# Joint value projection for differential head pairs 1 and 2, with the order of the gate projections rearranged around it

A Trainium2 kernel in Tile, reviewed for correctness before it was run.

## The reference

~~~python
import math
import jax, jax.numpy as jnp
from jax import lax
import numpy as np
D_MODEL = 2048
BATCH = 1
SEQ = 512
DEPTH = 1
CHUNK = 64
PLE_DIM = 256
D_MIX = D_MODEL
RET_WIDTH = D_MIX // 2
DIFF_WIDTH = D_MIX - RET_WIDTH
RET_HEADS = 8
RET_DV = RET_WIDTH // RET_HEADS
RET_DK = RET_DV // 2
DIFF_HEADS = 8
DIFF_DV = DIFF_WIDTH // DIFF_HEADS
DIFF_DH = DIFF_DV // 2
Q_BLOCK = 128
ROPE_BASE = 10000.0
EPS = 1e-6
RET_Q_COLS = RET_HEADS * RET_DK
RET_K_COLS = RET_HEADS * RET_DK
RET_V_COLS = RET_WIDTH
RET_G_COLS = RET_WIDTH
DIFF_Q_COLS = DIFF_HEADS * 2 * DIFF_DH
DIFF_K_COLS = DIFF_HEADS * 2 * DIFF_DH
DIFF_V_COLS = DIFF_WIDTH
DIFF_G_COLS = DIFF_WIDTH
D_IN = RET_Q_COLS + RET_K_COLS + RET_V_COLS + RET_G_COLS + DIFF_Q_COLS + DIFF_K_COLS + DIFF_V_COLS + DIFF_G_COLS
kernel_name = 'hybrid_retention_diffattn_layer'
F32 = jnp.float32
def rmsnorm(t, g):
    tf = t.astype(F32)
    out = tf * lax.rsqrt(jnp.mean(tf * tf, axis=-1, keepdims=True) + EPS) * g.astype(F32)
    return out.astype(t.dtype)
def rope(t, cos, sin):
    half = t.shape[-1] // 2
    t1, t2 = t[..., :half], t[..., half:]
    c = cos[None, :, None, :]
    s = sin[None, :, None, :]
    return jnp.concatenate([t1 * c - t2 * s, t1 * s + t2 * c], axis=-1)
def retention(q, k, v):
    b, s = q.shape[:2]
    n = s // CHUNK
    log_g = jnp.log1p(-jnp.exp2(-5.0 - jnp.arange(RET_HEADS, dtype=F32)))
    idx = jnp.arange(CHUNK, dtype=F32)
    d_intra = jnp.exp(jnp.abs(idx[:, None] - idx[None, :])[None] * log_g[:, None, None])
    xi = jnp.exp((idx + 1.0)[None, :] * log_g[:, None])
    zeta = jnp.exp((CHUNK - 1.0 - idx)[None, :] * log_g[:, None])
    g_chunk = jnp.exp(CHUNK * log_g)
    qc = q.astype(F32).reshape(b, n, CHUNK, RET_HEADS, RET_DK)
    kc = k.astype(F32).reshape(b, n, CHUNK, RET_HEADS, RET_DK)
    vc = v.astype(F32).reshape(b, n, CHUNK, RET_HEADS, RET_DV)
    scores = jnp.einsum('bnihd,bnjhd->bnhij', qc, kc) * d_intra
    intra = jnp.einsum('bnhij,bnjhe->bnihe', scores, vc)
    kv = jnp.einsum('bnjhd,bnjhe,hj->nbhde', kc, vc, zeta)
    def step(state, kv_n):
        return state * g_chunk[None, :, None, None] + kv_n, state
    _, r_prev = lax.scan(step, jnp.zeros((b, RET_HEADS, RET_DK, RET_DV), F32), kv)
    cross = jnp.einsum('bnihd,nbhde->bnihe', qc, r_prev) * xi.T[None, None, :, :, None]
    return (intra + cross).reshape(b, s, RET_HEADS, RET_DV)
def diff_attention(q, k, v, lam):
    b, s = q.shape[:2]
    nb = s // Q_BLOCK
    scale = DIFF_DH ** -0.5
    key_chunk = jnp.arange(s) // CHUNK
    kf = k.astype(F32)
    vf = v.astype(F32)
    qb = (q.astype(F32) * scale).reshape(b, nb, Q_BLOCK, DIFF_HEADS, 2, DIFF_DH).transpose(1, 0, 2, 3, 4, 5)
    def block(args):
        q_blk, blk = args
        q_chunk = (blk * Q_BLOCK + jnp.arange(Q_BLOCK)) // CHUNK
        mask = key_chunk[None, :] <= q_chunk[:, None]
        sc = jnp.einsum('bqhcd,bkhcd->bhcqk', q_blk, kf)
        sc = jnp.where(mask, sc, -jnp.inf)
        pr = jax.nn.softmax(sc, axis=-1)
        attn = pr[:, :, 0] - lam * pr[:, :, 1]
        return jnp.einsum('bhqk,bkhe->bqhe', attn, vf)
    out = lax.map(block, (qb, jnp.arange(nb)))
    return out.transpose(1, 0, 2, 3, 4).reshape(b, s, DIFF_HEADS, DIFF_DV)
def setup_inputs(seed: int = 0) -> dict:
    key = jax.random.key(seed)
    ks = jax.random.split(key, 20)
    nrm = lambda k_, shape: jax.random.normal(k_, shape, F32)
    return {
        'x': nrm(ks[0], (BATCH, SEQ, D_MODEL)),
        'p': nrm(ks[1], (DEPTH, BATCH, SEQ, PLE_DIM)),
        'attn_norm': 1.0 + 0.01 * nrm(ks[2], (DEPTH, D_MODEL)),
        'w_in': nrm(ks[3], (DEPTH, D_MODEL, D_IN)) * D_MODEL ** -0.5,
        'ret_gn': 1.0 + 0.01 * nrm(ks[4], (DEPTH, RET_WIDTH)),
        'diff_qn': 1.0 + 0.01 * nrm(ks[5], (DEPTH, DIFF_DH)),
        'diff_kn': 1.0 + 0.01 * nrm(ks[6], (DEPTH, DIFF_DH)),
        'diff_lq1': 0.1 * nrm(ks[7], (DEPTH, DIFF_DH)),
        'diff_lk1': 0.1 * nrm(ks[8], (DEPTH, DIFF_DH)),
        'diff_lq2': 0.1 * nrm(ks[9], (DEPTH, DIFF_DH)),
        'diff_lk2': 0.1 * nrm(ks[10], (DEPTH, DIFF_DH)),
        'diff_subln': 1.0 + 0.01 * nrm(ks[11], (DEPTH, DIFF_DV)),
        'w_out': nrm(ks[12], (DEPTH, D_MIX, D_MODEL)) * D_MIX ** -0.5,
        'ple_norm': 1.0 + 0.01 * nrm(ks[13], (DEPTH, D_MODEL)),
        'w_ple_gate': nrm(ks[14], (DEPTH, D_MODEL, D_MODEL)) * D_MODEL ** -0.5,
        'w_ple_proj': nrm(ks[15], (DEPTH, PLE_DIM, D_MODEL)) * PLE_DIM ** -0.5,
    }
def reference(x, p, attn_norm, w_in, ret_gn, diff_qn, diff_kn, diff_lq1, diff_lk1, diff_lq2, diff_lk2, diff_subln, w_out, ple_norm, w_ple_gate, w_ple_proj):
    b, s, _ = x.shape
    pos = jnp.arange(s, dtype=F32)
    inv_freq = ROPE_BASE ** (-jnp.arange(RET_DK // 2, dtype=F32) / (RET_DK // 2))
    ang = pos[:, None] * inv_freq[None, :]
    cos, sin = jnp.cos(ang), jnp.sin(ang)
    o1 = RET_Q_COLS
    o2 = o1 + RET_K_COLS
    o3 = o2 + RET_V_COLS
    o4 = o3 + RET_G_COLS
    o5 = o4 + DIFF_Q_COLS
    o6 = o5 + DIFF_K_COLS
    o7 = o6 + DIFF_V_COLS
    h = x
    for i in range(DEPTH):
        u = rmsnorm(h, attn_norm[i])
        z = u @ w_in[i]
        rq, rk, rv, rg, dq, dk, dv, dg = jnp.split(z, [o1, o2, o3, o4, o5, o6, o7], axis=-1)
        rq = rope(rq.reshape(b, s, RET_HEADS, RET_DK).astype(F32), cos, sin)
        rk = rope(rk.reshape(b, s, RET_HEADS, RET_DK).astype(F32), cos, sin) * RET_DK ** -0.5
        ro = retention(rq, rk, rv.reshape(b, s, RET_HEADS, RET_DV))
        ro = rmsnorm(ro, ret_gn[i].reshape(RET_HEADS, RET_DV)).reshape(b, s, RET_WIDTH)
        ro = ro * jax.nn.silu(rg.astype(F32))
        lam_init = 0.8 - 0.6 * math.exp(-0.3 * i)
        lam = (jnp.exp(jnp.sum(diff_lq1[i].astype(F32) * diff_lk1[i].astype(F32)))
               - jnp.exp(jnp.sum(diff_lq2[i].astype(F32) * diff_lk2[i].astype(F32))) + lam_init)
        dq = rmsnorm(dq.reshape(b, s, DIFF_HEADS, 2, DIFF_DH), diff_qn[i])
        dk = rmsnorm(dk.reshape(b, s, DIFF_HEADS, 2, DIFF_DH), diff_kn[i])
        do = diff_attention(dq, dk, dv.reshape(b, s, DIFF_HEADS, DIFF_DV), lam)
        do = rmsnorm(do, diff_subln[i]) * (1.0 - lam_init)
        do = do.reshape(b, s, DIFF_WIDTH) * jax.nn.silu(dg.astype(F32))
        mixed = jnp.concatenate([ro, do], axis=-1).astype(h.dtype)
        h = h + mixed @ w_out[i]
        gate = jax.nn.sigmoid(rmsnorm(h, ple_norm[i]) @ w_ple_gate[i])
        h = h + gate * (p[i] @ w_ple_proj[i])
    return h
_first_inputs = setup_inputs
def setup_inputs(seed=0):
    import zlib
    import numpy as np
    out = dict(_first_inputs(seed))
    spreads = {}
    factors = {'attn_norm': 6.205,
     'ret_gn': 59.335,
     'diff_qn': 8.0,
     'diff_kn': 8.0,
     'diff_lq1': 29.584,
     'diff_lk1': 46.096,
     'diff_lq2': 29.401,
     'diff_lk2': 44.706,
     'diff_subln': 64.0,
     'ple_norm': 64.0,
     'p': 2.668,
     'w_ple_gate': 4.004,
     'w_ple_proj': 2.668}
    for name, (base, spread) in spreads.items():
        noise = np.random.default_rng([zlib.crc32(name.encode()), seed]).standard_normal(out[name].shape)
        drawn = base * np.exp(spread * noise) if base else spread * noise
        out[name] = __import__('jax').numpy.asarray(drawn.astype(out[name].dtype))
    for name, factor in factors.items():
        out[name] = (out[name] * factor).astype(out[name].dtype)
    return out
_narrow_inputs = setup_inputs
def setup_inputs(seed=0):
    out = dict(_narrow_inputs(seed))
    wider = {'attn_norm': 3.03, 'ret_gn': 6.46, 'ple_norm': 12.0, 'w_ple_gate': 3.29}
    for name, times in wider.items():
        mean = out[name].mean()
        out[name] = (mean + times * (out[name] - mean)).astype(out[name].dtype)
    return out
_drawn_inputs = setup_inputs
def setup_inputs(seed=0):
    import zlib
    import numpy as np
    out = dict(_drawn_inputs(seed))
    spreads = {}
    factors = {}
    for name, (base, spread) in spreads.items():
        noise = np.random.default_rng([zlib.crc32(name.encode()), seed]).standard_normal(out[name].shape)
        drawn = base * np.exp(spread * noise) if base else spread * noise
        out[name] = __import__('jax').numpy.asarray(drawn.astype(out[name].dtype))
    for name, factor in factors.items():
        out[name] = (out[name] * factor).astype(out[name].dtype)
    return out
~~~

## The kernel before

This version passed the check below.

~~~python
from collections import defaultdict
from contextlib import ExitStack
from functools import partial
import numpy as np
import concourse.bass as bass
import concourse.tile as tile
from concourse import mybir
from concourse.masks import make_identity
from concourse._compat import with_exitstack
F32 = mybir.dt.float32
F32R = mybir.dt.float32r
AF = mybir.ActivationFunctionType
ALU = mybir.AluOpType
AX = mybir.AxisListType
P = 128
S = 512
D = 2048
KB = D // P
EPS = 1e-6
CW = 256
OFF_RQ, OFF_RK, OFF_RV, OFF_RG = 0, 512, 1024, 2048
OFF_DQ, OFF_DK, OFF_DV, OFF_DG = 3072, 4096, 5120, 6144
NEG = -1.0e30
AHEAD = 600
WARM = 8
SCORES = ((7, 11, 15, 19), (9, 13, 17, 21))
TURNS = ((10, 14, 18, 22), (12, 16, 20, 24))
VALUES = (25, 29)
NORMS = (28, 32)
QK = (4, 6)
RET = (0, 2, 2, 5, 7, 4, 3)
NORM_SET = "natural_log_exp_and_others"
def f(ap):
    return ap.bitcast(F32)
@with_exitstack
def tile_layer(
    ctx: ExitStack,
    tc: tile.TileContext,
    xT: bass.AP,
    pT: bass.AP,
    w_in: bass.AP,
    w_out: bass.AP,
    w_gate: bass.AP,
    w_proj: bass.AP,
    cols: bass.AP,
    lams: bass.AP,
    cosT: bass.AP,
    sinT: bass.AP,
    decay: bass.AP,
    outT: bass.AP,
):
    nc = tc.nc
    PSUM = bass.MemoryType.PSUM
    const = ctx.enter_context(tc.tile_pool(name="const", bufs=1))
    upool = ctx.enter_context(tc.tile_pool(name="upool", bufs=1))
    wpool = ctx.enter_context(tc.tile_pool(name="wpool", bufs=4))
    onp = ctx.enter_context(tc.tile_pool(name="onp", bufs=1))
    tmp = ctx.enter_context(tc.tile_pool(name="tmp", bufs=2))
    small = ctx.enter_context(tc.tile_pool(name="small", bufs=4))
    ps = ctx.enter_context(tc.tile_pool(name="ps", bufs=1, space=PSUM))
    def bank(tag, bufs, name):
        return ps.tile([P, S], F32, tag=tag, name=name, bufs=bufs)
    nc.scalar.preload_act_table_set(NORM_SET)
    ident = const.tile([P, P], F32, name="ident")
    make_identity(nc, ident)
    ones = const.tile([P, P], F32R, name="ones")
    nc.vector.memset(f(ones), 1.0)
    bd = const.tile([P, P], F32R, name="bd")
    nc.vector.memset(f(bd), 0.0)
    nc.vector.memset(f(bd)[0:64, 0:64], 1.0)
    nc.vector.memset(f(bd)[64:128, 64:128], 1.0)
    ct = const.tile([P, 43], F32, name="ct")
    nc.sync.dma_start(ct, cols)
    g_attn, g_ple, g_ret = ct[:, 0:16], ct[:, 16:32], ct[:, 32:40]
    g_dk = ct[:, 41:42]
    eps1 = const.tile([P, 1], F32, name="eps1")
    nc.vector.memset(eps1, EPS)
    eps2 = const.tile([P, 1], F32, name="eps2")
    nc.vector.memset(eps2, 2 * EPS)
    g_dq = const.tile([P, 1], F32, name="g_dq")
    nc.vector.tensor_scalar(g_dq, ct[:, 40:41], 0.125, None, ALU.mult)
    g_sub = const.tile([P, 1], F32, name="g_sub")
    nc.vector.tensor_scalar(g_sub, ct[:, 42:43], 0.8, None, ALU.mult)
    def split(hi, lo, src, gain=None):
        if gain is None:
            nc.scalar.activation(hi, src, AF.Copy)
            nc.vector.tensor_tensor(lo, src, f(hi), ALU.subtract)
        else:
            nc.scalar.activation(hi, src, AF.Copy, scale=gain)
            nc.vector.scalar_tensor_tensor(lo, src, gain, f(hi), ALU.mult, ALU.subtract)
    def mm3(out, ah, al, bh, bl, start, stop):
        nc.tensor.matmul(out, lhsT=ah, rhs=bh, start=start, stop=False, skip_group_check=True)
        nc.tensor.matmul(out, lhsT=ah, rhs=bl, start=False, stop=False, skip_group_check=True)
        nc.tensor.matmul(out, lhsT=al, rhs=bh, start=False, stop=stop, skip_group_check=True)
    def wchunk(wd, n0, nk, name):
        wv = wd.rearrange("(kb p) n -> p kb n", p=P)
        for k0 in range(0, nk, 4):
            kn = min(4, nk - k0)
            with tc.high_priority(offset=AHEAD):
                raw = wpool.tile([P, 4, CW], F32, tag="wraw", name=f"wr_{name}_{k0}", bufs=2)
                nc.sync.dma_start(raw[:, :kn, :], wv[:, k0:k0 + kn, n0:n0 + CW])
            for s in range(0, kn, 2):
                with tc.high_priority(offset=AHEAD):
                    wh = wpool.tile([P, 2, CW], F32R, tag="whi", name=f"wh_{name}_{k0 + s}")
                    wl = wpool.tile([P, 2, CW], F32R, tag="wlo", name=f"wl_{name}_{k0 + s}")
                    split(wh, wl, raw[:, s:s + 2, :])
                yield k0 + s, wh, wl
    def fm_products(acc, k, nk, wh, wl, mh, ml):
        for j in range(2):
            c = slice(j * P, (j + 1) * P)
            mm3(acc[j], wh[:, c], wl[:, c], mh[k], ml[k], k == 0, k == nk - 1)
    u_hi, u_lo = [], []
    def v_products(acc, k, wh, wl):
        for t in range(4):
            c = slice(t * P, (t + 1) * P)
            o = acc[t // 2][:, (t % 2) * CW:(t % 2 + 1) * CW]
            mm3(o, u_hi[k][:, c], u_lo[k][:, c], wh, wl, k == 0 and t % 2 == 0, k == KB - 1)
    agenda = defaultdict(list)
    clock = [0]
    def after(n, *todo):
        agenda[clock[0] + n].extend(todo)
    def tick():
        clock[0] += 1
        for step in agenda.pop(clock[0], ()):
            step()
    def run(job):
        for _ in job:
            tick()
    def flush():
        while agenda:
            tick()
    def proj_fm(wd, n0, nk, mh, ml, name, done, tag=("acc", 4)):
        acc = [bank(*tag, f"acc_{name}_{j}") for j in range(2)]
        for k0, wh, wl in wchunk(wd, n0, nk, name):
            for s in range(2):
                fm_products(acc, k0 + s, nk, wh[:, s, :], wl[:, s, :], mh, ml)
            if k0 + 2 < nk:
                yield
        done(acc)
        yield
    def proj_v(n0, name, done, tag=("acc", 4)):
        acc = [bank(*tag, f"acc_{name}_{j}") for j in range(2)]
        for k0, wh, wl in wchunk(w_in, n0, KB, name):
            for s in range(2):
                v_products(acc, k0 + s, wh[:, s, :], wl[:, s, :])
            if k0 + 2 < KB:
                yield
        done(acc)
        yield
    rcol = const.tile([P, 4], F32, name="rcol")
    R1 = const.tile([P, S], F32, name="R1")
    def split_v(acc, pool, name):
        vh = pool.tile([P, 4, CW], F32R, tag="vh", name=f"vh_{name}")
        vl = pool.tile([P, 4, CW], F32R, tag="vl", name=f"vl_{name}")
        for t in range(4):
            o = acc[t // 2][:, (t % 2) * CW:(t % 2 + 1) * CW]
            split(vh[:, t, :], vl[:, t, :], o, rcol[:, t:t + 1])
        return vh, vl
    def rsqrt(y, z, ss, scale):
        nc.scalar.activation(y, ss, AF.Ln, scale=scale)
        nc.scalar.activation(y, y, AF.Exp, scale=-0.5)
        nc.scalar.activation(z, y, AF.Square)
        nc.vector.scalar_tensor_tensor(z, ss, -0.5 * scale, z, ALU.mult, ALU.mult)
    def row_norm(ssum):
        def rms_inv(out, src, a, y, z):
            nc.vector.tensor_scalar(a, src, 1.0 / D, EPS, ALU.mult, ALU.add)
            rsqrt(y, z, a, 1.0)
            nc.vector.scalar_tensor_tensor(out, z, 1.5, y, ALU.add, ALU.mult)
        sh = tmp.tile([P, S], F32R, tag="hi", name="s1h", bufs=1)
        sl = tmp.tile([P, S], F32R, tag="lo", name="s1l", bufs=1)
        split(sh, sl, ssum)
        pc = bank("tp", 1, "rc_ps")
        for t in range(4):
            c = slice(t * P, (t + 1) * P)
            nc.tensor.matmul(pc[:, 2 * t:2 * t + 2], lhsT=sh[:, c], rhs=ones[:, 0:2],
                             start=True, stop=False, skip_group_check=True)
            nc.tensor.matmul(pc[:, 2 * t:2 * t + 2], lhsT=sl[:, c], rhs=ones[:, 0:2],
                             start=False, stop=True, skip_group_check=True)
        pr = bank("o", 1, "r1_ps")
        nc.tensor.matmul(pr, lhsT=ones, rhs=sh, start=True, stop=False)
        nc.tensor.matmul(pr, lhsT=ones, rhs=sl, start=False, stop=True)
        rms_inv(rcol, pc[:, 0:8].rearrange("p (t two) -> p t two", two=2)[:, :, 0],
                *(small.tile([P, 4], F32, tag="sts", name=f"rc{i}") for i in range(3)))
        rms_inv(R1, pr, tmp.tile([P, S], F32, tag="t0", name="r1a"),
                tmp.tile([P, S], F32, tag="y", name="r1y", bufs=1),
                tmp.tile([P, S], F32, tag="sq", name="r1z"))
    def squares(src, eps, name, pool=tmp):
        sq = pool.tile([P, S], F32, tag="sq", name=f"sq_{name}", bufs=2)
        nc.scalar.activation(sq, src, AF.Square)
        sh = pool.tile([P, S], F32R, tag="hi", name=f"sqh_{name}", bufs=1)
        sl = pool.tile([P, S], F32R, tag="lo", name=f"sql_{name}", bufs=1)
        nc.scalar.activation(sh, sq, AF.Identity, bias=eps)
        nc.vector.scalar_tensor_tensor(sl, sq, eps, f(sh), ALU.add, ALU.subtract)
        return sq, sh, sl
    def squares2(src, eps2, name, pool):
        lo, hi = slice(0, 64), slice(64, P)
        sq = pool.tile([P, S], F32, tag="sq", name=f"sq_{name}", bufs=2)
        s2 = pool.tile([P, S], F32R, tag="hi", name=f"sqh_{name}", bufs=1)
        sb = pool.tile([P, S], F32, tag="sqb", name=f"sqb_{name}", bufs=1)
        nc.scalar.activation(sq[lo], src[lo], AF.Square)
        nc.scalar.activation(sb[lo], src[hi], AF.Square)
        nc.vector.tensor_tensor(sq[lo], sq[lo], sb[lo], ALU.add)
        nc.scalar.activation(s2[lo], sq[lo], AF.Identity, bias=eps2[lo])
        nc.vector.scalar_tensor_tensor(s2[hi], sq[lo], eps2[lo], f(s2)[lo], ALU.add, ALU.subtract)
        return sq, s2, None
    def normed(t, sq, sel, width, tag, name, cut=None):
        z, sh, sl = sq
        ss = bank(tag, 1, f"ss_{name}")
        nc.tensor.matmul(ss, lhsT=sel, rhs=sh, start=True, stop=sl is None)
        if sl is not None:
            nc.tensor.matmul(ss, lhsT=sel, rhs=sl, start=False, stop=True)
        y = tmp.tile([P, S], F32, tag="y", name=f"y_{name}", bufs=1)
        rsqrt(y, z, ss, 1.0 / width)
        if cut is not None:
            nc.vector.scalar_tensor_tensor(y, ss, cut, y, ALU.is_lt, ALU.mult)
        nc.vector.tensor_tensor(t, t, y, ALU.mult)
        nc.vector.scalar_tensor_tensor(t, z, 1.5, t, ALU.add, ALU.mult)
    with ExitStack() as st:
        xp = st.enter_context(tc.tile_pool(name="xp", bufs=1))
        ssum = xp.tile([P, S], F32, name="ssum")
        warm = bank("tp", 1, "warm")
        wide = xp.tile([P, S], F32R, name="wide")
        nc.vector.memset(f(wide), 1.0)
        for _ in range(WARM):
            nc.tensor.matmul(warm, lhsT=wide[:, :P], rhs=wide, start=True, stop=True)
        start = [[bank(*tag, f"acc_{name}0_{j}") for j in range(2)]
                 for tag, name in ((("acc", 4), "dv"), (("sc", 2), "dq"))]
        for k in range(KB):
            xt = xp.tile([P, S], F32, tag=f"xt{k}", name=f"xt{k}")
            nc.sync.dma_start(xt, xT[k * P:(k + 1) * P, :])
            if k % 2 == 0:
                raw, wh, wl = ([wpool.tile([P, 2, CW], dt, tag=tag, name=f"{tag}{i}_{k}", bufs=n)
                                for i in range(2)] for tag, dt, n in
                               (("wraw", F32, 2), ("whi", F32R, 4), ("wlo", F32R, 4)))
            for i, off in enumerate((OFF_DV, OFF_DQ)):
                nc.sync.dma_start(raw[i][:, k % 2, :], w_in[k * P:(k + 1) * P, off:off + CW])
            uh = upool.tile([P, S], F32R, tag=f"uh{k}", name=f"uh{k}")
            ul = upool.tile([P, S], F32R, tag=f"ul{k}", name=f"ul{k}")
            split(uh, ul, xt, g_attn[:, k:k + 1])
            u_hi.append(uh)
            u_lo.append(ul)
            for i in range(2):
                split(wh[i][:, k % 2, :], wl[i][:, k % 2, :], raw[i][:, k % 2, :])
            v_products(start[0], k, wh[0][:, k % 2, :], wl[0][:, k % 2, :])
            fm_products(start[1], k, KB, wh[1][:, k % 2, :], wl[1][:, k % 2, :], u_hi, u_lo)
            sq = ssum if k == 0 else tmp.tile([P, S], F32, tag="sq", name=f"xsq{k}")
            nc.scalar.activation(sq, xt, AF.Square)
            if k:
                nc.vector.tensor_tensor(ssum, ssum, sq, ALU.add)
        row_norm(ssum)
    lt = const.tile([P, 4, 64], F32, name="lt")
    nc.sync.dma_start(lt, lams)
    lsum = const.tile([P, 2], F32, name="lsum")
    lpr = const.tile([P, 2, 64], F32, name="lpr")
    nc.vector.tensor_tensor(lpr[:, 0, :], lt[:, 0, :], lt[:, 1, :], ALU.mult)
    nc.vector.tensor_tensor(lpr[:, 1, :], lt[:, 2, :], lt[:, 3, :], ALU.mult)
    nc.vector.tensor_reduce(lsum, lpr, AX.X, ALU.add)
    lexp = const.tile([P, 2], F32, name="lexp")
    nc.scalar.activation(lexp, lsum, AF.Exp)
    lam = const.tile([P, 1], F32, name="lam")
    nc.vector.tensor_tensor(lam, lexp[:, 0:1], lexp[:, 1:2], ALU.subtract)
    nc.vector.tensor_scalar(lam, lam, 0.2, None, ALU.add)
    coef = const.tile([P, 2], F32, name="coef")
    labs = const.tile([P, 1], F32, name="labs")
    nc.vector.scalar_tensor_tensor(labs, lam, -1.0, lam, ALU.mult, ALU.max)
    nc.vector.tensor_scalar(labs, labs, 1.0, None, ALU.max)
    nc.vector.reciprocal(coef[:, 0:1], labs)
    nc.vector.scalar_tensor_tensor(coef[:, 1:2], lam, -1.0, coef[:, 0:1], ALU.mult, ALU.mult)
    eps_d = const.tile([P, 1], F32, name="eps_d")
    nc.vector.tensor_scalar(eps_d, coef[:, 0:1], coef[:, 0:1], EPS, ALU.mult, ALU.mult)
    nc.vector.tensor_scalar(eps_d, eps_d, 2.0**-62, 2.0, ALU.max, ALU.mult)
    thr = const.tile([P, 1], F32, name="thr")
    nc.vector.tensor_scalar(thr, coef[:, 0:1], 0.5, 2.0**64, ALU.min, ALU.mult)
    nc.vector.tensor_scalar(thr, thr, thr, None, ALU.mult)
    def silus(acc, out, back):
        for j in range(2):
            nc.vector.tensor_tensor(out[j], acc[j], R1, ALU.mult)
        for j in range(2):
            ins = nc.scalar.activation(out[j], out[j], AF.Silu)
        if back:
            with tc.issue_after(ins.ins):
                nc.scalar.preload_act_table_set(NORM_SET)
    on_d = [onp.tile([P, S], F32, tag=f"ond{h}", name=f"ond{h}") for h in range(8)]
    A0, A1 = slice(0, 64), slice(64, 128)
    with ExitStack() as st:
        dp = st.enter_context(tc.tile_pool(name="dp", bufs=2))
        kz = [[dp.tile([P, S], F32R, tag=f"kz{j}{i}", name=f"kz{j}{i}", bufs=1) for i in range(2)]
              for j in range(2)]
        for pair in kz:
            for i, oth in enumerate((A1, A0)):
                nc.vector.memset(f(pair[i])[oth], 0.0)
        def stack_q(t, h):
            qa = dp.tile([P, S], F32R, tag="qa", name=f"qa{h}")
            qb = dp.tile([P, S], F32R, tag="qb", name=f"qb{h}")
            nc.scalar.activation(qa[A0], t[A0], AF.Copy, scale=g_dq[A0])
            nc.scalar.activation(qb[A1], t[A1], AF.Copy, scale=g_dq[A1])
            nc.vector.scalar_tensor_tensor(qa[A1], t[A0], g_dq[A0], f(qa)[A0], ALU.mult, ALU.subtract)
            nc.vector.scalar_tensor_tensor(qb[A0], t[A1], g_dq[A1], f(qb)[A1], ALU.mult, ALU.subtract)
            return qa, qb
        def stack_k(t, h):
            k0 = dp.tile([P, S], F32R, tag="k0", name=f"k0{h}")
            k1 = dp.tile([P, S], F32R, tag="k1", name=f"k1{h}")
            z0, z1 = kz[h % 2]
            nc.scalar.activation(k0[A0], t[A0], AF.Copy, scale=g_dk[A0])
            nc.scalar.activation(k1[A1], t[A1], AF.Copy, scale=g_dk[A1])
            nc.vector.tensor_copy(k0[A1], f(k0)[A0])
            nc.vector.tensor_copy(k1[A0], f(k1)[A1])
            nc.vector.scalar_tensor_tensor(z0[A0], t[A0], g_dk[A0], f(k0)[A0], ALU.mult, ALU.subtract)
            nc.vector.scalar_tensor_tensor(z1[A1], t[A1], g_dk[A1], f(k1)[A1], ALU.mult, ALU.subtract)
            return k0, k1
        def diff_steps(h, pair):
            own = {}
            j = h % 2
            def scores(b):
                qa, qb = pair["q", j]
                k0, k1 = pair["k", j]
                L = (b + 1) * P
                c = slice(b * P, (b + 1) * P)
                sts = small.tile([P, 4], F32, tag="sts", name=f"sts{h}_{b}")
                pt = [dp.tile([P, S], F32, tag=f"p{i}", name=f"p{i}_{h}_{b}") for i in range(2)]
                for i, (qs, ks) in enumerate(((qa, k0), (qb, k1))):
                    sc = bank("sc", 2, f"sc{h}_{b}_{i}")[:, :L]
                    nc.tensor.matmul(sc, lhsT=qs[:, c], rhs=ks[:, :L], start=True, stop=False)
                    nc.tensor.matmul(sc, lhsT=qs[:, c], rhs=kz[j][i][:, :L], start=False, stop=True)
                    nc.vector.memset(sc[A0, L - 64:L], NEG)
                    nc.vector.tensor_reduce(sts[:, i:i + 1], sc, AX.X, ALU.max, negate=True)
                    nc.scalar.activation(pt[i][:, :L], sc, AF.Exp, bias=sts[:, i:i + 1],
                                         accum_out=sts[:, 2 + i:3 + i])
                rs = small.tile([P, 2], F32, tag="rs", name=f"rs{h}_{b}")
                nc.vector.reciprocal(rs, sts[:, 2:4])
                nc.vector.tensor_tensor(rs, rs, coef, ALU.mult)
                nc.scalar.activation(pt[0][:, :L], pt[0][:, :L], AF.Copy, scale=rs[:, 0:1])
                nc.vector.scalar_tensor_tensor(pt[0][:, :L], pt[1][:, :L], rs[:, 1:2], pt[0][:, :L],
                                               ALU.mult, ALU.add)
                own[b] = pt[0]
            def turn(b):
                if b == 0:
                    own["ath"] = dp.tile([P, 13 * P], F32R, tag="ath", name=f"ath{h}")
                    own["atl"] = dp.tile([P, 13 * P], F32R, tag="atl", name=f"atl{h}")
                L = (b + 1) * P
                tr = bank("tp", 1, f"tr{h}_{b}")
                for kb in range(b + 1):
                    nc.tensor.transpose(tr[:, kb * P:(kb + 1) * P], own[b][:, kb * P:(kb + 1) * P], ident)
                trv = tr[:, :L].rearrange("p (k q) -> p k q", q=P)
                hv, lv = (own[n].rearrange("p (x q) -> p x q", q=P)[:, b:b + 3 * b + 1:3, :]
                          for n in ("ath", "atl"))
                split(hv, lv, trv)
            def values():
                vh, vl = pair["v"]
                o = bank("o", 1, f"od{h}")
                hc = slice(j * P, (j + 1) * P)
                for kb in range(4):
                    c = slice((kb * 3 + kb) * P, (kb * 3 + 4) * P)
                    mm3(o[:, kb * P:], vh[:, kb, hc], vl[:, kb, hc], own["ath"][:, c], own["atl"][:, c],
                        kb == 0, kb == 3)
                own["o"] = dp.tile([P, S], F32, tag="ot", name=f"ot{h}", bufs=1)
                nc.scalar.activation(own["o"], o, AF.Copy)
                own["sq"] = squares2(own["o"], eps_d, f"d{h}", dp)
            def norm():
                normed(own["o"], own["sq"], ones, P, ("tp", "o")[j], f"d{h}", cut=thr)
                nc.vector.scalar_tensor_tensor(on_d[h], own["o"], g_sub, on_d[h], ALU.mult, ALU.mult)
            return scores, turn, values, norm
        def pair_jobs(hp):
            pair = {}
            def v_done(acc):
                pair["v"] = split_v(acc, dp, f"dv{hp}")
            def qk_done(which, stack):
                def done(acc):
                    pre = []
                    for j in range(2):
                        t = tmp.tile([P, S], F32, tag="t0", name=f"t0_{which}{hp}_{j}")
                        nc.vector.tensor_tensor(t, acc[j], R1, ALU.mult)
                        pre.append(t)
                    sqs = [squares(pre[0], eps1, f"{which}{hp}_0")]
                    def step(j):
                        if j:
                            sqs.append(squares(pre[1], eps1, f"{which}{hp}_1"))
                        normed(pre[j], sqs[j], bd, 64, ("tp", "o")[j], f"{which}{hp}_{j}")
                        pair[which, j] = stack(pre[j], 2 * hp + j)
                    after(QK[0], lambda: step(0))
                    after(QK[1], lambda: step(1))
                    if which == "k":
                        queue_heads()
                return done
            def queue_heads():
                for j, (s, t, v, n) in enumerate((diff_steps(2 * hp + j, pair) for j in range(2))):
                    for b in range(4):
                        after(SCORES[j][b], partial(s, b))
                        after(TURNS[j][b], partial(t, b))
                    after(VALUES[j], v)
                    after(NORMS[j], n)
            return v_done, qk_done("q", stack_q), qk_done("k", stack_k)
        for hp in range(4):
            v_done, q_done, k_done = pair_jobs(hp)
            if hp == 0:
                v_done(start[0])
                q_done(start[1])
            else:
                run(proj_fm(w_in, OFF_DQ + hp * CW, KB, u_hi, u_lo, f"dq{hp}", q_done))
            run(proj_fm(w_in, OFF_DK + hp * CW, KB, u_hi, u_lo, f"dk{hp}", k_done))
            if hp:
                run(proj_v(OFF_DV + hp * CW, f"dv{hp}", v_done))
            run(proj_fm(w_in, OFF_DG + hp * CW, KB, u_hi, u_lo, f"dg{hp}",
                        lambda acc, hp=hp: silus(acc, [on_d[2 * hp + j] for j in range(2)], True)))
        ahead = []
        for off, name in ((OFF_RQ, "rq0"), (OFF_RK, "rk0")):
            run(proj_fm(w_in, off, KB, u_hi, u_lo, name, ahead.append))
        run(proj_v(OFF_RV, "rv0", ahead.append, ("sc", 2)))
        flush()
    onr_pool = ctx.enter_context(tc.tile_pool(name="onr", bufs=1))
    on_r = [onr_pool.tile([P, S], F32, tag=f"onr{h}", name=f"onr{h}") for h in range(8)]
    with ExitStack() as st:
        rp = st.enter_context(tc.tile_pool(name="rp", bufs=2))
        rc = st.enter_context(tc.tile_pool(name="rc", bufs=1))
        cr = rc.tile([P, S], F32, name="cr")
        sr = rc.tile([P, S], F32, name="sr")
        nc.sync.dma_start(cr, cosT)
        nc.sync.dma_start(sr, sinT)
        nc.vector.tensor_tensor(cr, cr, R1, ALU.mult)
        nc.vector.tensor_tensor(sr, sr, R1, ALU.mult)
        def rope(acc, name):
            zs = tmp.tile([P, S], F32, tag="sq", name=f"zs_{name}")
            t = tmp.tile([P, S], F32, tag="t0", name=f"rt_{name}")
            for a in range(4):
                b = a ^ 1
                nc.scalar.activation(zs[32 * a:32 * a + 32], acc[32 * b:32 * b + 32], AF.Copy)
            nc.vector.tensor_tensor(t, acc, cr, ALU.mult)
            nc.vector.tensor_tensor(zs, zs, sr, ALU.mult)
            nc.vector.tensor_tensor(t, t, zs, ALU.add)
            return t
        def ret_steps(h, qkv):
            own = {}
            (qd, qz), ks = qkv["q", h], qkv["k", h]
            vh, vl = qkv["v"]
            hc = slice((h % 2) * P, (h % 2 + 1) * P)
            def scores(k0):
                if k0 == 0:
                    own["dec"] = rp.tile([P, S], F32, tag="dec", name=f"dec{h}")
                    nc.sync.dma_start(own["dec"], decay[h])
                for kb in (k0, k0 + 1):
                    N = S - kb * P
                    c = slice(kb * P, (kb + 1) * P)
                    sc = bank("sc", 2, f"rs{h}_{kb}")
                    nc.tensor.matmul(sc[:, :N], lhsT=ks[:, c], rhs=qd[:, kb * P:], start=True, stop=False)
                    nc.tensor.matmul(sc[:, :N], lhsT=ks[:, c], rhs=qz[:, kb * P:], start=False, stop=True)
                    sf = rp.tile([P, S], F32, tag="sf", name=f"sf{h}_{kb}")
                    sh = rp.tile([P, S], F32R, tag="sh", name=f"sh{h}_{kb}")
                    sl = rp.tile([P, S], F32R, tag="sl", name=f"sl{h}_{kb}")
                    nc.vector.tensor_tensor(sf[:, :N], sc[:, :N], own["dec"][:, :N], ALU.mult)
                    split(sh[:, :N], sl[:, :N], sf[:, :N])
                    own[kb] = sh, sl
            def values(k0):
                if k0 == 0:
                    own["o"] = bank("o", 1, f"or{h}")
                o = own["o"]
                for kb in (k0, k0 + 1):
                    N = S - kb * P
                    sh, sl = own[kb]
                    mm3(o[:, kb * P:], vh[:, kb, hc], vl[:, kb, hc], sh[:, :N], sl[:, :N], kb == 0, kb == 3)
                if k0:
                    nc.scalar.activation(on_r[h], o, AF.Copy)
                    own["sq"] = squares2(on_r[h], eps2, f"r{h}", rp)
            def norm():
                normed(on_r[h], own["sq"], ones, P, "tp", f"r{h}")
            return scores, values, norm
        due = [0]
        def queue_ret(h, qkv):
            s, v, n = ret_steps(h, qkv)
            due[0] = max(due[0], clock[0] + RET[6])
            for t, step in zip(RET, (partial(s, 0), partial(v, 0), partial(s, 2), partial(v, 2), n)):
                agenda[due[0] + t].append(step)
            due[0] += RET[5]
        for g in range(2):
            qkv = {}
            def q_done(acc, g=g, qkv=qkv):
                for j in range(2):
                    t = rope(acc[j], f"q{g}_{j}")
                    for i, (half, oth) in enumerate(((A0, A1), (A1, A0))):
                        qd = rc.tile([P, S], F32R, tag=f"qd{j}{i}", name=f"qd{g}_{j}{i}")
                        nc.scalar.activation(qd[half], t[half], AF.Copy)
                        nc.vector.tensor_copy(qd[oth], f(qd)[half])
                        qz = rc.tile([P, S], F32R, tag=f"qz{j}{i}", name=f"qz{g}_{j}{i}")
                        nc.gpsimd.memset(f(qz)[oth], 0.0)
                        nc.vector.tensor_tensor(qz[half], t[half], f(qd)[half], ALU.subtract)
                        qkv["q", 4 * g + 2 * j + i] = qd, qz
            def k_done(acc, g=g, qkv=qkv):
                for j in range(2):
                    t = rope(acc[j], f"k{g}_{j}")
                    for i, (half, oth) in enumerate(((A0, A1), (A1, A0))):
                        ks = rc.tile([P, S], F32R, tag=f"ks{j}{i}", name=f"ks{g}_{j}{i}")
                        nc.scalar.activation(ks[half], t[half], AF.Copy)
                        nc.vector.tensor_tensor(ks[oth], t[half], f(ks)[half], ALU.subtract)
                        qkv["k", 4 * g + 2 * j + i] = ks
            if g == 0:
                q_done(ahead[0])
                k_done(ahead[1])
            else:
                run(proj_fm(w_in, OFF_RQ + g * CW, KB, u_hi, u_lo, f"rq{g}", q_done))
                run(proj_fm(w_in, OFF_RK + g * CW, KB, u_hi, u_lo, f"rk{g}", k_done))
            for hp in range(2 * g, 2 * g + 2):
                def v_done(acc, hp=hp, qkv=qkv):
                    mine = {**qkv, "v": split_v(acc, rp, f"rv{hp}")}
                    queue_ret(2 * hp, mine)
                    queue_ret(2 * hp + 1, mine)
                if hp == 0:
                    v_done(ahead[2])
                else:
                    run(proj_v(OFF_RV + hp * CW, f"rv{hp}", v_done))
        ahead = []
        for i in range(2):
            run(proj_fm(w_in, OFF_RG + i * CW, KB, u_hi, u_lo, f"rg{i}", ahead.append))
        flush()
    mixp = ctx.enter_context(tc.tile_pool(name="mixp", bufs=1))
    m_hi, m_lo = ([mixp.tile([P, S], F32R, tag=f"{t}{b}", name=f"{t}{b}") for b in range(KB)]
                  for t in ("mh", "ml"))
    def gate(n, acc):
        g = [tmp.tile([P, S], F32, tag="t0", name=f"rg_{n}_{j}") for j in range(2)]
        silus(acc, g, False)
        for j in range(2):
            h = 2 * n + j
            nc.vector.scalar_tensor_tensor(g[j], on_r[h], g_ret[:, h:h + 1], g[j], ALU.mult, ALU.mult)
            split(m_hi[h], m_lo[h], g[j])
    for n in range(4):
        if n < 2:
            gate(n, ahead[n])
        else:
            run(proj_fm(w_in, OFF_RG + n * CW, KB, u_hi, u_lo, f"rg{n}", partial(gate, n)))
        for h in (2 * n, 2 * n + 1):
            split(m_hi[8 + h], m_lo[8 + h], on_d[h])
    h_hi, h_lo, h_sb = [], [], []
    ssum = mixp.tile([P, S], F32, name="ssum2")
    def residual(n, ao):
        for j in range(2):
            b = 2 * n + j
            pool, tag = (onp, f"ond{b}") if b < 8 else (onr_pool, f"onr{b - 8}")
            ht = pool.tile([P, S], F32, tag=tag, name=f"h{b}")
            nc.scalar.dma_start(ht, xT[b * P:(b + 1) * P, :])
            nc.vector.tensor_tensor(ht, ao[j], ht, ALU.add)
            hh = upool.tile([P, S], F32R, tag=f"uh{b}", name=f"hh{b}")
            hl = upool.tile([P, S], F32R, tag=f"ul{b}", name=f"hl{b}")
            split(hh, hl, ht, g_ple[:, b:b + 1])
            sq = ssum if b == 0 else tmp.tile([P, S], F32, tag="sq", name=f"hsq{b}")
            nc.scalar.activation(sq, ht, AF.Square)
            if b:
                nc.vector.tensor_tensor(ssum, ssum, sq, ALU.add)
            h_hi.append(hh)
            h_lo.append(hl)
            h_sb.append(ht)
    for n in range(8):
        run(proj_fm(w_out, n * CW, KB, m_hi, m_lo, f"o{n}", lambda acc, n=n: residual(n, acc)))
    p_hi, p_lo = [], []
    for k in range(2):
        pt = tmp.tile([P, S], F32, tag="t0", name=f"pt{k}")
        nc.scalar.dma_start(pt, pT[k * P:(k + 1) * P, :])
        ph = mixp.tile([P, S], F32R, tag=f"mh{8 + k}", name=f"ph{k}")
        pl = mixp.tile([P, S], F32R, tag=f"ml{8 + k}", name=f"pl{k}")
        split(ph, pl, pt)
        p_hi.append(ph)
        p_lo.append(pl)
    sh = tmp.tile([P, S], F32R, tag="hi", name="s2h", bufs=1)
    sl = tmp.tile([P, S], F32R, tag="lo", name="s2l", bufs=1)
    split(sh, sl, ssum)
    pr = bank("tp", 1, "r2_ps")
    nc.tensor.matmul(pr, lhsT=ones, rhs=sh, start=True, stop=False)
    nc.tensor.matmul(pr, lhsT=ones, rhs=sl, start=False, stop=True)
    a2 = tmp.tile([P, S], F32, tag="t0", name="a2")
    nc.vector.tensor_scalar(a2, pr, 1.0 / D, EPS, ALU.mult, ALU.add)
    y2 = tmp.tile([P, S], F32, tag="y", name="y2", bufs=1)
    z2 = tmp.tile([P, S], F32, tag="sq", name="z2")
    nc.scalar.preload_act_table_set(NORM_SET)
    rsqrt(y2, z2, a2, 1.0)
    nc.vector.scalar_tensor_tensor(R1, z2, 1.5, y2, ALU.add, ALU.mult)
    def ple(n, tags=(("sc", 2), ("sc", 2))):
        pp = [bank(*tags[j], f"pp{n}_{j}") for j in range(2)]
        for _, wh, wl in wchunk(w_proj, n * CW, 2, f"pp{n}"):
            for k in range(2):
                fm_products(pp, k, 2, wh[:, k, :], wl[:, k, :], p_hi, p_lo)
        return pp
    def output(b, ag, pp, c):
        n = c.stop - c.start
        g = tmp.tile([P, S], F32, tag="t0", name=f"fg{b}_{c.start}")[:, :n]
        nc.vector.tensor_tensor(g, ag, R1[:, c], ALU.mult)
        nc.scalar.activation(g, g, AF.Sigmoid)
        nc.vector.tensor_tensor(g, pp[:, c], g, ALU.mult)
        nc.vector.tensor_tensor(h_sb[b][:, c], h_sb[b][:, c], g, ALU.add)
        nc.sync.dma_start(outT[b * P:(b + 1) * P, c], h_sb[b][:, c])
    def outputs(n, ag):
        pp = ple(n)
        for j in range(2):
            output(2 * n + j, ag[j], pp[j], slice(0, S))
    for n in range(7):
        run(proj_fm(w_gate, n * CW, KB, h_hi, h_lo, f"pg{n}", partial(outputs, n)))
    pp = ple(7, (("tp", 1), ("o", 1)))
    wv = w_gate.rearrange("(kb p) n -> p kb n", p=P)
    with tc.high_priority(offset=AHEAD):
        last = []
        for k0 in range(0, KB, 4):
            raw = wpool.tile([P, 4, CW], F32, tag="wraw", name=f"wr_pg7_{k0}", bufs=2)
            nc.sync.dma_start(raw, wv[:, k0:k0 + 4, 7 * CW:8 * CW])
            for s in range(0, 4, 2):
                wh, wl = (mixp.tile([P, 2, CW], F32R, tag=f"{t}{(k0 + s) // 2}", name=f"{t}_pg7_{k0 + s}")
                          for t in ("mh", "ml"))
                split(wh, wl, raw[:, s:s + 2, :])
                last.extend((wh[:, i, :], wl[:, i, :]) for i in range(2))
    for b, c in ((14, slice(0, S)), (15, slice(0, S // 2)), (15, slice(S // 2, S))):
        n = c.stop - c.start
        w = slice((b - 14) * P, (b - 13) * P)
        ag = bank("acc", 4, f"acc_pg7_{b}_{c.start}")[:, :n]
        for k, (wh, wl) in enumerate(last):
            mm3(ag, wh[:, w], wl[:, w], h_hi[k][:, c], h_lo[k][:, c], k == 0, k == KB - 1)
        output(b, ag, pp[b - 14], c)
def _tables():
    pos = np.arange(S, dtype=np.float32)
    inv = np.float32(10000.0) ** (-np.arange(32, dtype=np.float32) / np.float32(32))
    ang = (pos[:, None] * inv[None, :].astype(np.float32)).astype(np.float32)
    cos, sin = np.cos(ang).T, np.sin(ang).T
    cosT = np.concatenate([cos, cos, cos, cos], 0).astype(np.float32)
    sinT = np.concatenate([-sin, sin, -sin, sin], 0).astype(np.float32)
    j = np.arange(P)[:, None]
    i = np.arange(S)[None, :]
    lg = np.log1p(-np.exp2(-5.0 - np.arange(8)))
    dec = np.exp(np.abs(i - j)[None] * lg[:, None, None]) * 64.0 ** -0.5
    dec = np.where((j // 64 <= i // 64)[None], dec, 0.0).astype(np.float32)
    return np.ascontiguousarray(cosT), np.ascontiguousarray(sinT), np.ascontiguousarray(dec)
def kernel(**inputs):
    import concourse.bacc as _bacc
    from concourse.bass_utils import run_bass_kernel_spmd as _run
    a = {n: np.asarray(v) for n, v in inputs.items()}
    def blocks(v):
        return v.reshape(-1, P).T
    def twice(v):
        return np.concatenate([v, v]).reshape(P, 1)
    cols = np.concatenate(
        [blocks(a["attn_norm"][0]), blocks(a["ple_norm"][0]), blocks(a["ret_gn"][0]),
         twice(a["diff_qn"][0]), twice(a["diff_kn"][0]), a["diff_subln"][0].reshape(P, 1)], 1)
    lams = np.stack([a["diff_lq1"][0], a["diff_lk1"][0], a["diff_lq2"][0], a["diff_lk2"][0]])
    lams = np.broadcast_to(lams[None], (P, 4, 64))
    cosT, sinT, dec = _tables()
    arrays = {
        "xT": a["x"][0].T, "pT": a["p"][0, 0].T, "w_in": a["w_in"][0], "w_out": a["w_out"][0],
        "w_gate": a["w_ple_gate"][0], "w_proj": a["w_ple_proj"][0],
        "cols": cols, "lams": lams, "cosT": cosT, "sinT": sinT, "decay": dec,
    }
    arrays = {n: np.ascontiguousarray(v) for n, v in arrays.items()}
    nc = _bacc.Bacc("TRN2", target_bir_lowering=False, num_devices=1)
    args = [
        nc.dram_tensor(n, v.shape, mybir.dt.from_np(v.dtype), kind="ExternalInput").ap()
        for n, v in arrays.items()
    ]
    args.append(nc.dram_tensor("outT", (D, S), F32, kind="ExternalOutput").ap())
    with tile.TileContext(nc) as tc:
        tile_layer(tc, *args)
    r = _run(nc, [arrays], core_ids=[0])
    return np.ascontiguousarray(r.results[0]["outT"].T).reshape(1, S, D)
~~~

## The change

The value columns of differential head pairs 1 and 2 are projected in one pass with a 512-column moving operand. Each stationary block of `u` is then used once for both pairs instead of twice at 256 columns. The first and last two k-blocks are processed two accumulator banks at a time, so the pass can start before all four `acc` banks are free and can hand banks back early. The gate projections are moved so that each pair still spans the same number of ticks, and the values are kept in a dictionary indexed by pair.

~~~diff
--- before.py
+++ after.py
@@ -104,8 +104,20 @@
                     wh = wpool.tile([P, 2, CW], F32R, tag="whi", name=f"wh_{name}_{k0 + s}")
                     wl = wpool.tile([P, 2, CW], F32R, tag="wlo", name=f"wl_{name}_{k0 + s}")
                     split(wh, wl, raw[:, s:s + 2, :])
                 yield k0 + s, wh, wl
+    def wide_chunk(n0, name):
+        wv = w_in.rearrange("(kb p) n -> p kb n", p=P)
+        for k0 in range(0, KB, 2):
+            with tc.high_priority(offset=AHEAD):
+                raw = wpool.tile([P, 2, S], F32, tag="wraw", name=f"wr_{name}_{k0}", bufs=2)
+                nc.sync.dma_start(raw, wv[:, k0:k0 + 2, n0:n0 + S])
+            for k in range(2):
+                with tc.high_priority(offset=AHEAD):
+                    wh = wpool.tile([P, S], F32R, tag="whi", name=f"wh_{name}_{k0 + k}")
+                    wl = wpool.tile([P, S], F32R, tag="wlo", name=f"wl_{name}_{k0 + k}")
+                    split(wh, wl, raw[:, k, :])
+                yield k0 + k, wh, wl
     def fm_products(acc, k, nk, wh, wl, mh, ml):
         for j in range(2):
             c = slice(j * P, (j + 1) * P)
             mm3(acc[j], wh[:, c], wl[:, c], mh[k], ml[k], k == 0, k == nk - 1)
@@ -114,8 +126,12 @@
         for t in range(4):
             c = slice(t * P, (t + 1) * P)
             o = acc[t // 2][:, (t % 2) * CW:(t % 2 + 1) * CW]
             mm3(o, u_hi[k][:, c], u_lo[k][:, c], wh, wl, k == 0 and t % 2 == 0, k == KB - 1)
+    def wide_products(acc, k, wh, wl, blocks):
+        for t in blocks:
+            c = slice(t * P, (t + 1) * P)
+            mm3(acc[t], u_hi[k][:, c], u_lo[k][:, c], wh, wl, k == 0, k == KB - 1)
     agenda = defaultdict(list)
     clock = [0]
     def after(n, *todo):
         agenda[clock[0] + n].extend(todo)
@@ -146,17 +162,41 @@
             if k0 + 2 < KB:
                 yield
         done(acc)
         yield
+    def proj_wide(n0, name, done):
+        acc = [bank("acc", 4, f"acc_{name}_{t}") for t in range(4)]
+        held = []
+        for k, wh, wl in wide_chunk(n0, name):
+            if k in (0, 1, KB - 2, KB - 1):
+                held.append((k, wh, wl))
+                if k % 2:
+                    for blocks in ((0, 1), (2, 3)):
+                        for one in held:
+                            wide_products(acc, *one, blocks)
+                        if k == KB - 1:
+                            done(acc, blocks)
+                        if blocks[0] == 0:
+                            yield
+                    held = []
+                else:
+                    continue
+            else:
+                wide_products(acc, k, wh, wl, range(4))
+            yield
     rcol = const.tile([P, 4], F32, name="rcol")
     R1 = const.tile([P, S], F32, name="R1")
-    def split_v(acc, pool, name):
-        vh = pool.tile([P, 4, CW], F32R, tag="vh", name=f"vh_{name}")
-        vl = pool.tile([P, 4, CW], F32R, tag="vl", name=f"vl_{name}")
+    def values_of(pool, name, n, bufs):
+        return [pool.tile([P, 4, n], F32R, tag=t, name=f"{t}_{name}", bufs=bufs) for t in ("vh", "vl")]
+    def split_v(v, acc):
         for t in range(4):
             o = acc[t // 2][:, (t % 2) * CW:(t % 2 + 1) * CW]
-            split(vh[:, t, :], vl[:, t, :], o, rcol[:, t:t + 1])
-        return vh, vl
+            split(v[0][:, t, :], v[1][:, t, :], o, rcol[:, t:t + 1])
+    def split_wide(vs, acc, blocks):
+        n = S // len(vs)
+        for t in blocks:
+            for i, v in enumerate(vs):
+                split(v[0][:, t, :], v[1][:, t, :], acc[t][:, i * n:(i + 1) * n], rcol[:, t:t + 1])
     def rsqrt(y, z, ss, scale):
         nc.scalar.activation(y, ss, AF.Ln, scale=scale)
         nc.scalar.activation(y, y, AF.Exp, scale=-0.5)
         nc.scalar.activation(z, y, AF.Square)
@@ -345,9 +385,9 @@
                 hv, lv = (own[n].rearrange("p (x q) -> p x q", q=P)[:, b:b + 3 * b + 1:3, :]
                           for n in ("ath", "atl"))
                 split(hv, lv, trv)
             def values():
-                vh, vl = pair["v"]
+                vh, vl = vals[h // 2]
                 o = bank("o", 1, f"od{h}")
                 hc = slice(j * P, (j + 1) * P)
                 for kb in range(4):
                     c = slice((kb * 3 + kb) * P, (kb * 3 + 4) * P)
@@ -362,9 +402,10 @@
             return scores, turn, values, norm
         def pair_jobs(hp):
             pair = {}
             def v_done(acc):
-                pair["v"] = split_v(acc, dp, f"dv{hp}")
+                vals[hp] = values_of(dp, f"dv{hp}", CW, 2)
+                split_v(vals[hp], acc)
             def qk_done(which, stack):
                 def done(acc):
                     pre = []
                     for j in range(2):
@@ -389,20 +430,30 @@
                         after(TURNS[j][b], partial(t, b))
                     after(VALUES[j], v)
                     after(NORMS[j], n)
             return v_done, qk_done("q", stack_q), qk_done("k", stack_k)
+        vals = {}
+        def wide_done(acc, blocks):
+            if blocks[0] == 0:
+                vals.update((hp, values_of(dp, f"dv{hp}", CW, 2)) for hp in (1, 2))
+            split_wide([vals[1], vals[2]], acc, blocks)
+        def gates(hp):
+            run(proj_fm(w_in, OFF_DG + hp * CW, KB, u_hi, u_lo, f"dg{hp}",
+                        lambda acc: silus(acc, [on_d[2 * hp + j] for j in range(2)], True)))
         for hp in range(4):
             v_done, q_done, k_done = pair_jobs(hp)
             if hp == 0:
                 v_done(start[0])
                 q_done(start[1])
             else:
                 run(proj_fm(w_in, OFF_DQ + hp * CW, KB, u_hi, u_lo, f"dq{hp}", q_done))
             run(proj_fm(w_in, OFF_DK + hp * CW, KB, u_hi, u_lo, f"dk{hp}", k_done))
-            if hp:
-                run(proj_v(OFF_DV + hp * CW, f"dv{hp}", v_done))
-            run(proj_fm(w_in, OFF_DG + hp * CW, KB, u_hi, u_lo, f"dg{hp}",
-                        lambda acc, hp=hp: silus(acc, [on_d[2 * hp + j] for j in range(2)], True)))
+            if hp == 1:
+                run(proj_wide(OFF_DV + CW, "dv1", wide_done))
+            elif hp == 3:
+                run(proj_v(OFF_DV + 3 * CW, "dv3", v_done))
+            for g in ((0,), (), (1, 2), (3,))[hp]:
+                gates(g)
         ahead = []
         for off, name in ((OFF_RQ, "rq0"), (OFF_RK, "rk0")):
             run(proj_fm(w_in, off, KB, u_hi, u_lo, name, ahead.append))
         run(proj_v(OFF_RV, "rv0", ahead.append, ("sc", 2)))
@@ -498,9 +549,10 @@
                 run(proj_fm(w_in, OFF_RQ + g * CW, KB, u_hi, u_lo, f"rq{g}", q_done))
                 run(proj_fm(w_in, OFF_RK + g * CW, KB, u_hi, u_lo, f"rk{g}", k_done))
             for hp in range(2 * g, 2 * g + 2):
                 def v_done(acc, hp=hp, qkv=qkv):
-                    mine = {**qkv, "v": split_v(acc, rp, f"rv{hp}")}
+                    mine = {**qkv, "v": values_of(rp, f"rv{hp}", CW, 2)}
+                    split_v(mine["v"], acc)
                     queue_ret(2 * hp, mine)
                     queue_ret(2 * hp + 1, mine)
                 if hp == 0:
                     v_done(ahead[2])
~~~

## The check

The check is the build for the chip, then a run in the instruction-level simulator with its race detector on. The run must end, and the outputs must be finite and agree with the reference within bounds. The ways it can end:

A. it passes
B. a data race: two accesses to the same memory (SBUF, PSUM or DRAM) that nothing orders, a PSUM bank conflict among them
C. a semaphore race: a wait that different increments can meet, or an increment or clear that is not ordered with a wait and can change what the wait sees
D. deadlock or hang: instructions wait on each other for ever, whether the build finds the cycle, the simulator stops, or the run times out
E. NaN or inf turns up in an output or on the way
F. wrong values: finite, but they differ from the reference by more than the check allows
G. a read of memory that was never written or still holds another tile's data, or an access out of bounds
H. the build refuses the kernel: no space, an operand or instruction that the hardware rules do not allow, or a check of the builder such as low-precision accumulation
I. the chip stops the program with an error

## The review, before the run

**Tick counts.** `proj_fm` and `proj_v` yield 8 times each. `proj_wide` yields 2 (k = 0, 1), 12 (k = 2..13) and 2 (k = 14, 15), so 16. Pairs 1, 2 and 3 still take 32 ticks each, and pair 0 takes 16. `done` is called one tick before a job's last yield.

- Pair 0: dk0 covers 0–8 with `k_done` at 7, and dg0 covers 8–16 with its silu at 15.
- Pair 1: dq1 covers 16–24, dk1 24–32 with `k_done` at 31, and the wide pass 32–48.
- Pair 2: dq2 covers 48–56, dk2 56–64, dg1 64–72 and dg2 72–80.
- Pair 3: dq3 covers 80–88, dk3 88–96, dv3 96–104 and dg3 104–112.

**The gate tiles `on_d` (least trusted).** The writer is `silus(acc, [on_d[2 * hp + j] ...])`. The reader is the last line of `norm`: `scalar_tensor_tensor(on_d[h], own["o"], g_sub, on_d[h], ALU.mult, ALU.mult)`. That line reads `on_d[h]` as the gate and stores the gated result over it.

Only trace order puts the gate first, because Tile derives its dependencies from that order. `NORMS = (28, 32)` counts from `k_done`:

| pair | silu traced | norms traced | order |
|---|---|---|---|
| 0 | 15 | 35, 39 | gate first |
| 1 | 71 | 59, 63 | norm first |
| 2 | 79 | 91, 95 | gate first |
| 3 | 111 | 123, 127 | gate first |

In the earlier version dg1 covered 40–48 with its silu at 47, ahead of 59. The tuple `((0,), (), (1, 2), (3,))[hp]` now moves `gates(1)` behind dq2 and dk2. `NORMS` was not moved.

So `norm` for heads 2 and 3 is the first instruction to touch `on_d[2]` and `on_d[3]`. These tiles are in `onp`, `bufs=1`, with their own tags, in a pool open for the whole kernel. No earlier instruction writes those bytes. The instruction therefore reads never-written memory, which the simulator fills with NaN.

At tick 71 `silus` overwrites the tile with `acc*R1` and then Silu. If nothing objected to the read, the tile would end up holding the bare gate without the attention output. The NaN would be erased and the result would be finite but wrong. A tracker or the simulator should object at the read first.

**Value tiles.** `vals[0]` takes one of the two `vh`/`vl` slots. `vals[1]` and `vals[2]` are first written at clock 46. The readers of `vals[0]` are traced at 32 and 36, so its slot can be released and no slot cycle exists. `values` for pair 1 runs at 56 and 60, after the second half of `split_wide` at 47. `vals[3]` is first written at 103, after pair 1's readers.

**Weight buffers.** `raw [P, 2, S]` and `[P, 4, CW]` are both 1024 words. `wh [P, S]` matches `[P, 2, CW]`. `held` keeps at most two of the four `whi`/`wlo` slots. SBUF use does not grow.

**PSUM.** The wide pass takes all four `acc` banks. dk1's two banks are drained by `tensor_tensor(t, acc[j], R1, ...)`, traced before the pass begins. That drain depends on nothing in the pass, so there is no deadlock. Each accumulator is one full bank (512 fp32) and one group. `start` is set only on the first matmul of k = 0. The order k = 0, 1 for blocks (0, 1) and then (2, 3) keeps that flag first in every bank.

**Indices and layout.** The columns run from 5120+256 to 5888, inside the DV range. `split_wide` gives columns 0–255 to pair 1 and 256–511 to pair 2, with `rcol[:, t:t+1]` matching token block `t`. `vals[h // 2]` with `hc` by `j` selects the right head.

**Closures.** `gates` binds `hp` as a parameter. `vals` exists before any step runs. The retention path only changes how its tiles are allocated.

Races and semaphores are left to Tile, and the code adds no manual synchronisation.

Chances: A 2, B 1, C 0, D 2, E 20, F 13, G 57, H 4, I 1.

Forecast: G.

## The result

The version read memory that it had not written, or went out of bounds.

~~~text
RuntimeError: Attempt to read data for sbuf tensor ond2_754 (id: 148) accessed memory that's uninitialized
~~~

## The repair

A later version passed the same check. Against the failing version:

~~~diff
--- before.py
+++ after.py
@@ -451,7 +451,7 @@
                 run(proj_wide(OFF_DV + CW, "dv1", wide_done))
             elif hp == 3:
                 run(proj_v(OFF_DV + 3 * CW, "dv3", v_done))
-            for g in ((0,), (), (1, 2), (3,))[hp]:
+            for g in ((0, 1), (), (2,), (3,))[hp]:
                 gates(g)
         ahead = []
         for off, name in ((OFF_RQ, "rq0"), (OFF_RK, "rk0")):
~~~

## Why

**The fault.** `gates(1)` runs too late. The line `for g in ((0,), (), (1, 2), (3,))[hp]:` gives trip hp = 1 an empty tuple, so the gate projection of head pair 1 is traced in trip hp = 2, behind dq2 and dk2. The norm of pair 1 stays where it was, because `NORMS = (28, 32)` counts ticks from the `k_done` of pair 1.

The two touch the same tiles. `silus` writes `on_d[2]` and `on_d[3]` first with `acc[j] * R1`, then with Silu. The last line of `norm`, `scalar_tensor_tensor(on_d[h], own["o"], g_sub, on_d[h], ALU.mult, ALU.mult)`, reads `on_d[h]` as the gate and stores the product over it. Tile derives dependencies from trace order, so it keeps whichever came first in the code.

**The count.** Every `proj_fm` yields 8 times, `proj_wide` 16 times, and a `proj_fm` calls `done` just before its last yield, one tick before the job's end.

- Pair 0 fills ticks 0 to 16.
- dq1 fills 16 to 24 and dk1 24 to 32, so `k_done` of pair 1 runs at 31. Its norms fall due at 59 (head 2) and 63 (head 3).
- The wide pass fills 32 to 48, dq2 48 to 56 and dk2 56 to 64. dg1 fills 64 to 72, with its `silus` call at 71.

At tick 59, inside dk2, the norm of head 2 is traced and reads `on_d[2]`. The tile comes from `onp`, with one buffer and its own tag, and no earlier instruction writes it. The message names `ond2_754`, which is that tile, and calls its memory uninitialized. In the version before the change dg1 filled 40 to 48 with its `silus` at 47, ahead of 59.

**The repair.** One line changes: `((0, 1), (), (2,), (3,))[hp]`. Now dg0 fills 8 to 16 and dg1 16 to 24, so `silus` for pair 1 is traced at 23. dq1 fills 24 to 32 and dk1 32 to 40, so `k_done` runs at 39 and the norms at 67 and 71.

The other pairs hold as well. For pair 2, `k_done` is at 71, its gate at 79 and its norms at 99 and 103. For pair 3, the gate is at 111 and the norms at 123 and 127.

This is a cure and not a silencing. The gate value exists before the multiplication that needs it, and the product is no longer overwritten by a later gate. The version with this line passed the whole check, comparison with the reference included.

**What has nothing to do with it.** The repair leaves `wide_chunk`, `wide_products`, `proj_wide`, `values_of`, `split_wide` and the `vals` dictionary untouched, and they passed with it. The change to `v_done` in the retention section is also untouched.

**Not settled.** The run stopped at its first bad read, so the same fault in head 3 (norm at 63, gate at 71) follows from the count but no message shows it. Keeping `gates(1)` late and moving only the norms of pair 1 past tick 71 is no simple alternative: `own["o"]` has tag `ot` with `bufs=1`, so the `values` step of head 3, at 60, would need the slot that the norm of head 2 had not yet released; not run.

## On a chip

By the code, yes: `norm` would multiply whatever bytes lie in `on_d[2]` and `on_d[3]`, and the later `silus` would overwrite the product without reading it. `split(m_hi[8 + h], m_lo[8 + h], on_d[h])` would then feed the bare gate into the output projection, so heads 2 and 3 would lose their attention result and the output would be wrong with nothing in the kernel to flag it. This rests on the kernel's code; no chip run is shown.

## The review in hindsight

The review was right on the cause, the tiles and the letter. The deciding step was its table of traced ticks, which set each pair's `silus` against its two norms and found pair 1 at "71 | 59, 63 | norm first" while the other three pairs had the gate first.

Two things made that step possible. It counted the 16 yields of `proj_wide` and laid every job on the agenda's clock, where checking only that each pair keeps its total of ticks would have shown nothing. It also read the last line of `norm` as a read of `on_d[h]`, although the tile is its output too.

It then worked out that `silus` would erase the NaN and leave finite wrong values, and placed the refused read ahead of that. The tool's message names `ond2`, the first of the two tiles the review named. No real flaw shows in the argument.

## What to carry to other kernels

When work is queued by a tick count and a projection is moved between trips, recount the ticks for every consumer of its result, not just the total per trip. An instruction that updates a tile in place is also a reader, so the tile's first writer must come earlier in trace order. Tile keeps the order in which the code traces two conflicting accesses to a tile; it cannot know that the gate was meant to come before the norm.
